# A change to a kernel

A Trainium2 kernel in Tile. Each change is traced through the code before it is run; then its result is given, and at the end why.

## The inputs

From the reference program:

~~~python
D_MODEL = 1024
BATCH = 1
SEQ = 1024
DEPTH = 1
D_HEAD = 64
A_WIDTH = D_MODEL // 4
B_HEADS = (D_MODEL // 2) // D_HEAD
B_WIDTH = B_HEADS * D_HEAD
C_WIDTH = D_MODEL // 4
D_MIX = A_WIDTH + B_WIDTH + C_WIDTH
SPLIT_SIZES = (A_WIDTH, A_WIDTH, A_WIDTH,
               B_WIDTH, B_WIDTH, B_WIDTH,
               C_WIDTH, C_WIDTH)
IN_COLS = sum(SPLIT_SIZES)
DILATED_BRANCHES = ((128, 1), (512, 4), (2048, 16))
BLK = 128
NUM_BUCKETS = 32
MAX_DISTANCE = 2048
SHORT_CONV = 3
CONFORMER_CONV = 31
FFN_CONV = 3
D_FF = ((8 * D_MODEL // 3 + 127) // 128) * 128
EPS = 1e-6
NEG = -1e30
kernel_name = 'hybrid_shortconv_dilatedattn_conformer_trunk'
_drawn_inputs = setup_inputs
def setup_inputs(seed: int = 0) -> dict:
    key = jax.random.key(seed)
    ks = jax.random.split(key, 20)
    f32 = jnp.float32
    def nrm(k, shape, scale):
        return jax.random.normal(k, shape, f32) * scale
    return {
        'x': nrm(ks[0], (BATCH, SEQ, D_MODEL), 1.0),
        'norm_mix_g': 1.0 + nrm(ks[1], (DEPTH, D_MODEL), 0.02),
        'w_in': nrm(ks[2], (DEPTH, D_MODEL, IN_COLS), D_MODEL ** -0.5),
        'conv_a_w': nrm(ks[3], (DEPTH, SHORT_CONV, A_WIDTH), SHORT_CONV ** -0.5),
        'conv_c_w': nrm(ks[4], (DEPTH, CONFORMER_CONV, C_WIDTH), CONFORMER_CONV ** -0.5),
        'conv_c_b': nrm(ks[5], (DEPTH, C_WIDTH), 0.02),
        'ln_c_g': 1.0 + nrm(ks[6], (DEPTH, C_WIDTH), 0.02),
        'ln_c_b': nrm(ks[7], (DEPTH, C_WIDTH), 0.02),
        'out_norm_g': 1.0 + nrm(ks[8], (DEPTH, D_MIX), 0.02),
        'w_out': nrm(ks[9], (DEPTH, D_MIX, D_MODEL), D_MIX ** -0.5),
        'norm_ffn_g': 1.0 + nrm(ks[10], (DEPTH, D_MODEL), 0.02),
        'w_up': nrm(ks[11], (DEPTH, D_MODEL, 2 * D_FF), D_MODEL ** -0.5),
        'conv_f_w': nrm(ks[12], (DEPTH, FFN_CONV, 2 * D_FF), FFN_CONV ** -0.5),
        'w_down': nrm(ks[13], (DEPTH, D_FF, D_MODEL), D_FF ** -0.5),
        'rel_bias': nrm(ks[14], (NUM_BUCKETS, B_HEADS), 0.5),
        'final_g': 1.0 + nrm(ks[15], (D_MODEL,), 0.02),
    }
def setup_inputs(seed=0):
    import zlib
    import numpy as np
    out = dict(_drawn_inputs(seed))
    spreads = {}
    factors = {'conv_c_b': 3.675,
     'ln_c_g': 5.919,
     'ln_c_b': 7.292,
     'out_norm_g': 3.947,
     'norm_ffn_g': 5.157,
     'final_g': 2.867}
    for name, (base, spread) in spreads.items():
        noise = np.random.default_rng([zlib.crc32(name.encode()), seed]).standard_normal(out[name].shape)
        drawn = base * np.exp(spread * noise) if base else spread * noise
        out[name] = __import__('jax').numpy.asarray(drawn.astype(out[name].dtype))
    for name, factor in factors.items():
        out[name] = (out[name] * factor).astype(out[name].dtype)
    return out
~~~

## The kernel

This version passes the check below.

~~~python
from contextlib import ExitStack
import math
import numpy as np
import concourse.bass as bass
import concourse.tile as tile
from concourse import mybir
F32 = mybir.dt.float32
F32R = mybir.dt.float32r
AF = mybir.ActivationFunctionType
ALU = mybir.AluOpType
P = 128
S = 1024
D = 1024
KT = D // P
TT = S // P
NH = 8
DFF = 2816
FT = DFF // P
EPS = 1e-6
NB = 32
MAXD = 2048
L = 1152
OFF = {}
_o = 0
for _n, _w in (("g1", 8), ("gout", 8), ("g2", 8), ("gf", 8), ("cwa", 6), ("cwc", 62),
               ("cbc", 2), ("lng", 2), ("lnb", 2), ("cwf", 3 * 44), ("eps", 1)):
    OFF[_n] = _o
    _o += _w
NPAR = _o
def body(tc, x_t, par, cst, rel, oneh, nlnc, wc, w_cols, wv, w_out, w_up, w_down, out):
    nc = tc.nc
    es = ExitStack()
    V, A, G, T = nc.vector, nc.scalar, nc.gpsimd, nc.tensor
    def pool(name, side=None, space=None, bufs=1):
        kw = dict(name=name, bufs=bufs)
        if space is not None:
            kw["space"] = space
        if side is not None:
            kw["side"] = side
        if space != bass.MemoryType.DRAM:
            kw["reuse_waits"] = "tile"
        cm = tc.tile_pool(**kw)
        return cm, cm.__enter__()
    def close(*cms):
        for cm in cms:
            cm.__exit__(None, None, None)
    PS = bass.MemoryType.PSUM
    ms = tc.manual_schedule(engines={mybir.EngineType.PE})
    ms.__enter__()
    c_dr, dr = pool("dr", space=bass.MemoryType.DRAM)
    c_const, const = pool("const", "left")
    c_w, wp = pool("w", "right")
    def f(ap):
        return ap.bitcast(F32)
    def split(src, hi, lo, lo_eng, g=None):
        if g is None:
            cp = A.copy(hi, src)
            lo_eng.tensor_tensor(out=lo, in0=src, in1=f(hi), op=ALU.subtract)
        else:
            cp = A.activation(out=hi, in_=src, func=AF.Copy, scale=g)
            V.scalar_tensor_tensor(out=lo, in0=src, scalar=g, in1=f(hi), op0=ALU.mult, op1=ALU.subtract)
        return cp
    def load_w(src, pl=None, lo_eng=None):
        pl = pl or wp
        raw = wp.tile([P, 1024], F32, name="w_raw", tag="w_raw", bufs=2)
        nc.sync.dma_start(out=raw, in_=src)
        nb = 2 if pl is wp else 3
        hi = pl.tile([P, 1024], F32R, name="w_hi", tag="w_hi", bufs=nb)
        lo = pl.tile([P, 1024], F32R, name="w_lo", tag="w_lo", bufs=nb)
        split(raw, hi, lo, lo_eng or G)
        return hi, lo
    def mm3(ps, whi, wlo, xhi, xlo, start, stop):
        T.matmul(ps, whi, xhi, start=start, stop=False)
        T.matmul(ps, whi, xlo, start=False, stop=False)
        T.matmul(ps, wlo, xhi, start=False, stop=stop)
    pr = const.tile([P, NPAR], F32, name="pr")
    nc.scalar.dma_start(out=pr, in_=par)
    ident = const.tile([P, P], F32, name="ident")
    ones = const.tile([P, 1], F32, name="ones")
    V.memset(ones, 1.0)
    def col(name, i):
        return pr[:, OFF[name] + i:OFF[name] + i + 1]
    def stat_mm(psum, sq, nt, tag="mm"):
        st = psum.tile([P, 8], F32, name="st_ps", tag=tag)
        for t in range(nt):
            T.matmul(st[:, t:t + 1], sq[:, t * P:(t + 1) * P], ones, start=True, stop=True)
        return st
    def stat_fin(st, scale, eps, nt):
        c = const.tile([P, 8], F32, name="st_c", tag="st_c", bufs=4)
        if eps is None:
            V.tensor_scalar(out=c[:, :nt], in0=st[:, :nt], scalar1=scale, scalar2=None, op0=ALU.mult)
        else:
            V.tensor_scalar(out=c[:, :nt], in0=st[:, :nt], scalar1=scale, scalar2=eps,
                            op0=ALU.mult, op1=ALU.add)
            A.activation(out=c[:, :nt], in_=c[:, :nt], func=AF.Sqrt)
            V.reciprocal(out=c[:, :nt], in_=c[:, :nt])
        return c
    n_scr = [0]
    def bcast_rows(psum, c, nrow, pl, tag="mm"):
        tp = psum.tile([P, P], F32, name="tr_ps", tag=tag)
        T.transpose(out=tp[:nrow, :], in_=c[:, :nrow], identity=ident)
        r = pl.tile([16, P], F32, name="tr_r", tag="tr_r", bufs=2)
        V.tensor_copy(r[:nrow], tp[:nrow, :])
        n_scr[0] += 1
        d = dr.tile([nrow, P], F32, name=f"scr{n_scr[0]}")
        nc.sync.dma_start(out=d, in_=r[:nrow])
        return d
    def row_to(d, dst):
        nc.sync.dma_start(out=dst, in_=d.rearrange("(o a) b -> o (a b)", o=1).broadcast_to([P, S]))
    def bcast(psum, c, dst, tag="mm"):
        row_to(bcast_rows(psum, c, 8, const, tag), dst)
    class Rows:
        def __init__(self, sq, scale):
            self.sq, self.scale = sq, scale
        def sums(self):
            self.ps = mmt("rows")
            for t in range(8):
                T.matmul(self.ps[:, t:t + 1], self.sq[:, t * P:(t + 1) * P], ones, start=True, stop=True)
            self.c = stat_fin(self.ps, self.scale, EPS, 8)
        def rows(self, dst):
            for t in range(8):
                T.matmul(self.ps[:, t * P:(t + 1) * P], self.c[:, t:t + 1].broadcast_to([P, P]), ident,
                         start=True, stop=True)
            A.copy(dst, self.ps)
    c_mm, mm = pool("mm", space=PS, bufs=4)
    def mmt(name):
        return mm.tile([P, 1024], F32, name=name, tag="mm")
    c_y, yp = pool("y", "right")
    yb = [yp.tile([P, S], F32, name=f"yb{i}") for i in range(4)]
    c_x, xp = pool("xg", "right")
    xh, xl = {}, {}
    for k in (4, 5, 6, 7, 0, 1, 2, 3):
        xh[k] = xp.tile([P, S], F32R, name=f"xh{k}")
        xl[k] = xp.tile([P, S], F32R, name=f"xl{k}")
    r1b = xp.tile([P, S], F32, name="r1b")
    c_a0, a0 = pool("a0", "left")
    c_ev, ev = pool("ev", "left")
    yc = [ev.tile([P, S], F32, name=f"yc{i}") for i in range(2)]
    def evt(name):
        return ev.tile([P, 1054], F32, name=name, tag="ev", bufs=6)
    acc = evt("acc")
    grp = [mmt(f"c{i}") for i in range(3)]
    grp_mm = []
    def group(k, hi, lo):
        for i in range(3):
            b = (k % 2) * 384 + i * P
            for h in range(2):
                hs = slice(h * 512, (h + 1) * 512)
                mm3(grp[i][:, hs], hi[:, b:b + P], lo[:, b:b + P], xh[k][:, hs], xl[k][:, hs],
                    k == 0, k == KT - 1)
    for k in range(KT):
        xr = yb[k] if k < 4 else (yc[k - 4] if k < 6 else a0.tile([P, S], F32, name="g", tag="g", bufs=2))
        xs = x_t[k * P:(k + 1) * P, :]
        cuts = [(0, 512), (512, 1024)] if k == 0 else [(0, 1024)]
        a, b = cuts[0]
        nc.sync.dma_start(out=xr[:, a:b], in_=xs[:, a:b])
        if k % 2 == 0:
            raw = wp.tile([P, 1024], F32, name="w_raw", tag="w_raw", bufs=2)
            hi = wp.tile([P, 1024], F32R, name="w_hi", tag="w_hi", bufs=2)
            lo = wp.tile([P, 1024], F32R, name="w_lo", tag="w_lo", bufs=2)
            for q in (k, k + 1):
                b = slice((q - k) * 384, (q - k) * 384 + 384)
                nc.sync.dma_start(out=raw[:, b], in_=wc[q])
                split(raw[:, b], hi[:, b], lo[:, b], G)
                if q == 0:
                    nc.sync.dma_start(out=xr[:, 512:], in_=xs[:, 512:])
        if k == 1:
            nc.scalar.dma_start(out=ident, in_=cst)
        for a, b in cuts:
            split(xr[:, a:b], xh[k][:, a:b], xl[k][:, a:b], V, col("g1", k))
        sq = acc if k == 0 else evt("sq")
        A.activation(out=sq[:, :S], in_=xr, func=AF.Square)
        if k:
            V.tensor_tensor(out=acc[:, :S], in0=acc[:, :S], in1=sq[:, :S], op=ALU.add)
        grp_mm.append((k, hi, lo))
        if k == 5:
            for q in grp_mm:
                group(*q)
            grp_mm = []
        if k == 7:
            r1c = stat_fin(stat_mm(mm, acc, 8), 1.0 / D, EPS, 8)
            r1col = const.tile([P, 8], F32, name="r1col")
            V.tensor_copy(r1col, r1c)
            group(*grp_mm[0])
            bcast(mm, r1col, r1b)
            group(*grp_mm[1])
    hooks = {}
    def proj(i, name):
        hi, lo = load_w(w_cols[i])
        ps = mmt(name)
        for k in range(KT):
            for h in range(2):
                hs = slice(h * 512, (h + 1) * 512)
                ks = slice(k * P, (k + 1) * P)
                mm3(ps[:, hs], hi[:, ks], lo[:, ks], xh[k][:, hs], xl[k][:, hs], k == 0, k == KT - 1)
            for fn in hooks.pop(k, ()):
                fn()
        return ps
    def hook(k, fn):
        hooks.setdefault(k, []).append(fn)
    def stat_hook(sq, scale, eps, k0, k1, then):
        box = {}
        def first():
            box["c"] = stat_fin(stat_mm(mm, sq, 8), scale, eps, 8)
        hook(k0, first)
        hook(k1, lambda: then(bcast_rows(mm, box["c"], 8, const)))
    u = [evt("u0"), None]
    PADC = 30
    def c_val(i, ps):
        G.memset(u[i][:, :PADC], 0.0)
        V.tensor_tensor(out=u[i][:, PADC:PADC + S], in0=ps, in1=r1b, op=ALU.mult)
    def c_gate(i, ps):
        t = evt("gt")
        V.tensor_tensor(out=t[:, :S], in0=ps, in1=r1b, op=ALU.mult)
        A.activation(out=t[:, :S], in_=t[:, :S], func=AF.Sigmoid)
        V.tensor_tensor(out=u[i][:, PADC:PADC + S], in0=u[i][:, PADC:PADC + S], in1=t[:, :S], op=ALU.mult)
    def c_conv(i, taps):
        for j in taps:
            if j == 30:
                A.activation(out=yc[i], in_=u[i][:, PADC:PADC + S], func=AF.Identity,
                             scale=col("cwc", 30 * 2 + i), bias=col("cbc", i))
            else:
                V.scalar_tensor_tensor(out=yc[i], in0=u[i][:, j:j + S], scalar=col("cwc", j * 2 + i), in1=yc[i],
                                       op0=ALU.mult, op1=ALU.add)
    ps_g1 = proj(0, "cg1")
    c_val(0, grp[0])
    c_gate(0, grp[1])
    u[1] = evt("u1")
    c_val(1, grp[2])
    c_gate(1, ps_g1)
    vd = dr.tile([TT, P, NH * P], F32, name="vd")
    vps = [mmt(f"v{i}") for i in range(4)]
    for k in range(KT):
        if k % 2 == 0:
            raw = wp.tile([P, 1024], F32, name="w_raw", tag="w_raw", bufs=2)
            nc.sync.dma_start(out=raw.rearrange("p (b c) -> p b c", b=2),
                              in_=wv[k:k + 2].rearrange("b p c -> p b c"))
            hi = wp.tile([P, 1024], F32R, name="w_hi", tag="w_hi", bufs=2)
            lo = wp.tile([P, 1024], F32R, name="w_lo", tag="w_lo", bufs=2)
            split(raw, hi, lo, G)
        b = slice((k % 2) * 512, (k % 2) * 512 + 512)
        for t in range(TT):
            ts = slice(t * P, (t + 1) * P)
            mm3(vps[t // 2][:, (t % 2) * 512:(t % 2) * 512 + 512],
                xh[k][:, ts], xl[k][:, ts], hi[:, b], lo[:, b], k == 0, k == KT - 1)
    conv = [(i, j) for j in range(30, -1, -1) for i in (0, 1)]
    NFREE = 30
    for i, j in conv[:NFREE]:
        c_conv(i, (j,))
    for t0 in range(0, TT, 2):
        vts = []
        for t in (t0, t0 + 1):
            pv = vps[t0 // 2][:, (t % 2) * 512:(t % 2) * 512 + 512].rearrange("p (h c) -> p h c", c=64)
            vt = ev.tile([P, 8, 2, 64], F32R, name="vt", tag="fr", bufs=6)
            A.activation(out=vt[:, :, 0, :], in_=pv, func=AF.Copy, scale=r1col[:, t:t + 1])
            vts.append((t, pv, vt))
        for t, pv, vt in vts:
            vlast = V.scalar_tensor_tensor(out=vt[:, :, 1, :], in0=pv, scalar=r1col[:, t:t + 1],
                                           in1=f(vt[:, :, 0, :]), op0=ALU.mult, op1=ALU.subtract)
            nc.sync.dma_start(out=vd[t], in_=f(vt.rearrange("p h e c -> p (h e c)")))
    def conv_rest(n):
        with tc.issue_after(vlast.ins):
            for i, j in conv[cpos[0]:cpos[0] + n]:
                c_conv(i, (j,))
        cpos[0] += n
    cpos = [NFREE]
    fs = dr.tile([NH, P, L], F32, name="fs")
    rel_t = evt("rel_t")[:, :P]
    V.memset(rel_t, 0.0)
    nc.scalar.dma_start(out=rel_t[:NB, :NH], in_=rel)
    def strip_load(oq, lo_, w):
        nc.scalar.dma_start(out=oq[:, :w], in_=oneh[:, lo_:lo_ + w])
        nc.scalar.dma_start(out=oq[:NH, 512:512 + w], in_=nlnc[:, lo_:lo_ + w])
    def bias_strip(oq, lo_, w):
        fps = mmt("fps")
        if w < 512:
            strip_load(oq, lo_, w)
        T.matmul(fps[:, :w], rel_t, oq[:, :w], start=True, stop=True)
        V.scalar_tensor_tensor(out=oq[:NH, 512:512 + w], in0=fps[:NH, :w], scalar=-1.0,
                               in1=oq[:NH, 512:512 + w], op0=ALU.mult, op1=ALU.add)
        nc.scalar.dma_start(out=fs[:, :, lo_:lo_ + w],
                            in_=oq[:NH, 512:512 + w].rearrange("h (o l) -> h o l", o=1).broadcast_to([NH, P, w]))
    strip_load(yb[2], 0, 512)
    strip_load(yb[3], 512, 512)
    def sumsq(tiles, pl_tile):
        a = pl_tile("ss_a")
        for i, t in enumerate(tiles):
            if i == 0:
                A.activation(out=a[:, :S], in_=t, func=AF.Square)
            else:
                s = pl_tile("ss_s")
                A.activation(out=s[:, :S], in_=t, func=AF.Square)
                V.tensor_tensor(out=a[:, :S], in0=a[:, :S], in1=s[:, :S], op=ALU.add)
        return a
    qk = [dr.tile([2, P, S], F32, name=f"qk{i}") for i in range(8)]
    def proj_qk(i, pos, tmp=None):
        ps = proj(pos, "qk")
        t = tmp[0] if tmp else evt("qt")
        if i < 4:
            V.scalar_tensor_tensor(out=t[:, :S], in0=ps, scalar=-0.125, in1=r1b, op0=ALU.mult, op1=ALU.mult)
        else:
            V.tensor_tensor(out=t[:, :S], in0=ps, in1=r1b, op=ALU.mult)
        if tmp:
            hi, lo = tmp[1:]
        else:
            hi = ev.tile([P, S], F32R, name="q_hi", tag="fr", bufs=6)
            lo = ev.tile([P, S], F32R, name="q_lo", tag="fr", bufs=6)
        split(t[:, :S], hi, lo, V)
        nc.sync.dma_start(out=qk[i][0], in_=f(hi))
        nc.sync.dma_start(out=qk[i][1], in_=f(lo))
    yd = [dr.tile([2, P, S], F32, name=f"yd{i}") for i in range(4)]
    def a_gate(i):
        t = evt("ah")
        V.tensor_tensor(out=t[:, :S], in0=proj(1 + 3 * i, "ah"), in1=r1b, op=ALU.mult)
        G.tensor_tensor(out=t[:, :S], in0=t[:, :S], in1=r1b, op=ALU.mult)
        return t
    def a_conv(i, t):
        pd = evt("pd")
        G.memset(pd[:, :2], 0.0)
        V.tensor_tensor(out=pd[:, 2:2 + S], in0=proj(2 + 3 * i, "ac"), in1=t[:, :S], op=ALU.mult)
        A.activation(out=t[:, :S], in_=pd[:, 2:2 + S], func=AF.Copy, scale=col("cwa", 2 * 2 + i))
        for j in (1, 0):
            V.scalar_tensor_tensor(out=t[:, :S], in0=pd[:, j:j + S], scalar=col("cwa", j * 2 + i),
                                   in1=t[:, :S], op0=ALU.mult, op1=ALU.add)
        G.tensor_tensor(out=t[:, :S], in0=t[:, :S], in1=r1b, op=ALU.mult)
    def a_out(i, t):
        V.tensor_tensor(out=yb[i], in0=proj(3 + 3 * i, "ab"), in1=t[:, :S], op=ALU.mult)
    conv_rest(7)
    t0 = a_gate(0)
    conv_rest(6)
    hook(3, lambda: bias_strip(yb[2], 0, 512))
    hook(5, lambda: bias_strip(yb[3], 512, 512))
    a_conv(0, t0)
    hook(5, lambda: bias_strip(yb[2], 1024, 128))
    conv_rest(6)
    a_out(0, t0)
    conv_rest(100)
    lna = evt("ln_a")
    V.tensor_tensor(out=lna[:, :S], in0=yc[0], in1=yc[1], op=ALU.add)
    t1 = a_gate(1)
    lnm = evt("ln_m")
    stat_hook(lna, 1.0 / 256, None, 4, 6, lambda d: row_to(d, lnm[:, :S]))
    a_conv(1, t1)
    for i in (0, 1):
        V.tensor_tensor(out=yc[i], in0=yc[i], in1=lnm[:, :S], op=ALU.subtract)
    a = sumsq(yc, evt)
    lnr = evt("ln_r")
    stat_hook(a, 1.0 / 256, EPS, 5, 7, lambda d: row_to(d, lnr[:, :S]))
    a_out(1, t1)
    aa = sumsq(yb[:2], evt)
    def norm(tiles, o, rb):
        for i, t in enumerate(tiles):
            V.scalar_tensor_tensor(out=t, in0=t, scalar=col("gout", o + i), in1=rb[:, :S],
                                   op0=ALU.mult, op1=ALU.mult)
            hi = ev.tile([P, S], F32R, name="q_hi", tag="fr", bufs=6)
            lo = ev.tile([P, S], F32R, name="q_lo", tag="fr", bufs=6)
            split(t, hi, lo, V)
            nc.sync.dma_start(out=yd[o % 4 + i][0], in_=f(hi))
            nc.sync.dma_start(out=yd[o % 4 + i][1], in_=f(lo))
    rba = evt("gn_r")
    stat_hook(aa, 1.0 / 256, EPS, 4, 6, lambda d: row_to(d, rba[:, :S]))
    proj_qk(0, 7)
    for i in (0, 1):
        V.scalar_tensor_tensor(out=yc[i], in0=yc[i], scalar=col("lng", i), in1=lnr[:, :S],
                               op0=ALU.mult, op1=ALU.mult)
        A.activation(out=yc[i], in_=yc[i], func=AF.Silu, bias=col("lnb", i))
    ac = sumsq(yc, evt)
    norm(yb[:2], 0, rba)
    rbc = evt("gn_r")
    stat_hook(ac, 1.0 / 256, EPS, 3, 5, lambda d: row_to(d, rbc[:, :S]))
    proj_qk(4, 8)
    norm(yc, 6, rbc)
    proj_qk(1, 9)
    proj_qk(5, 10, (yb[2], yb[3].bitcast(F32R), yb[2].bitcast(F32R)))
    close(c_ev, c_mm)
    c_a1, a1 = pool("a1", "left")
    pss = {}
    for n, bufs in (("S", 1), ("L", 1), ("T", 2), ("V", 2), ("F", 1)):
        pss[n] = pool("ps" + n, space=PS, bufs=bufs)
    psS, psL, psT, psV, psF = (pss[n][1] for n in "SLTVF")
    def load_head(h):
        j, s = h // 2, (h % 2) * 64
        sa = a0.tile([P, S], F32R, name="sa", tag="sa", bufs=2)
        sb = a0.tile([P, S], F32R, name="sb", tag="sb", bufs=2)
        sm = a0.tile([P, S], F32R, name="sm", tag="sm", bufs=2)
        g = a0.tile([P, S], F32, name="g", tag="g", bufs=2)
        vv = a0.tile([P, TT, P], F32R, name="vv", tag="vv", bufs=2)
        for dst, src in ((sa, qk[j][0:1]), (sb, qk[j][1:2])):
            G.dma_start(out=dst, in_=src[:, s:s + 64, :].broadcast_to([2, 64, S]))
        G.dma_start(out=sm, in_=qk[4 + j][:, s:s + 64, :])
        fv = fs[h].rearrange("p l -> (p l)")[127:127 + P * (L - 1)].rearrange("(p l) -> p l", p=P)
        nc.sync.dma_start(out=g, in_=fv[:, :S])
        G.dma_start(out=vv, in_=vd[:, :, h * P:(h + 1) * P].rearrange("t p c -> p t c"))
        return sa, sb, sm, g, vv
    NPT = 3
    pth = [a1.tile([P, 4 * P], F32R, name=f"pth{i}") for i in range(NPT)]
    ptl = [a1.tile([P, 4 * P], F32R, name=f"ptl{i}") for i in range(NPT)]
    NPZ = 2
    pzh = [a1.tile([P, 4 * P], F32R, name=f"pzh{i}") for i in range(NPZ)]
    pzl = [a1.tile([P, 4 * P], F32R, name=f"pzl{i}") for i in range(NPZ)]
    for t in pzh + pzl:
        V.memset(f(t[:, :P]), 0.0)
    cnt = {"pt": 0, "pz": 0}
    den = [a1.tile([P, 16], F32, name=f"den{j}") for j in range(4)]
    mn = a1.tile([P, 64], F32, name="mn")
    SEG = {0: [256], 1: [256], 2: [384], 3: [512], 4: [512, 256], 5: [512, 256], 6: [512, 384], 7: [512, 512]}
    heads = {0: load_head(0), 1: load_head(1)}
    mark = {}
    def score(h, qi):
        sa, sb, sm, g, _ = heads[h]
        n = (qi + 1) * P
        if qi < 4:
            ps = psS.tile([P, 512], F32, name="s_ps", tag="s_ps")
        else:
            ps = psL.tile([P, 1024], F32, name="l_ps", tag="l_ps")
        o = 0
        for w in SEG[qi]:
            T.matmul(ps[:, o:o + w], sa[:, qi * P:(qi + 1) * P], sm[:, o:o + w], start=True, stop=False)
            T.matmul(ps[:, o:o + w], sb[:, qi * P:(qi + 1) * P], sm[:, o:o + w], start=False, stop=True)
            o += w
        p = a1.tile([P, (qi // 2 + 1) * 256], F32, name=f"p{qi // 2}", tag=f"p{qi // 2}", bufs=2)
        ix = h * 8 + qi
        m0 = 896 - P * qi
        V.tensor_tensor_reduce(out=p[:, :n], in0=ps[:, :n], in1=g[:, m0:m0 + n], op0=ALU.add, op1=ALU.min,
                               scale=1.0, scalar=3e38, accum_out=mn[:, ix:ix + 1])
        dc = (h % 2) * 8 + qi
        mark["exp"] = A.activation(out=p[:, :n], in_=p[:, :n], func=AF.Exp, scale=-1.0, bias=mn[:, ix:ix + 1],
                     accum_out=den[h // 2][:, dc:dc + 1])
        return p
    pvt = {}
    def t_chunk(h, pi, k0):
        p0, p1 = prob.get((h, 2 * pi)), prob.get((h, 2 * pi + 1))
        last = k0 == 2 * pi
        bl = [(p0, k0), (p1, k0)] + ([] if last else [(p0, k0 + 1)]) + [(p1, k0 + 1)]
        tp = psT.tile([P, 512], F32, name="t_ps", tag="t_ps")
        for i, (p, kj) in enumerate(bl):
            T.transpose(out=tp[:, i * P:(i + 1) * P], in_=p[:, kj * P:(kj + 1) * P], identity=ident)
        n = len(bl) * P
        if last:
            i = cnt["pz"] % NPZ
            cnt["pz"] += 1
            th, tl, o = pzh[i], pzl[i], P
        else:
            i = cnt["pt"] % NPT
            cnt["pt"] += 1
            th, tl, o = pth[i], ptl[i], 0
        mark[pi, k0] = A.copy(th[:, o:o + n], tp[:, :n])
        mark["v", pi, k0] = V.tensor_tensor(out=tl[:, o:o + n], in0=tp[:, :n], in1=f(th[:, o:o + n]), op=ALU.subtract)
        return h, pi, k0, th, tl
    def pv_chunk(h, pi, k0, th, tl):
        nk = 2 * pi + 2
        last = k0 == 2 * pi
        if pi % 2 == 0 and k0 == 0:
            pvt[h] = psV.tile([P, 512], F32, name="pv_ps", tag="pv_ps")
        ov = pvt[h][:, (pi % 2) * 256:(pi % 2) * 256 + 256]
        vv = heads[h][4]
        for kj in (k0, k0 + 1):
            w = vv[:, kj, :]
            for ii, t in enumerate((th, tl)):
                if not last:
                    r = t[:, (kj - k0) * 256:(kj - k0) * 256 + 256]
                elif kj == k0:
                    r = t[:, P:3 * P]
                else:
                    z = t[:, :P]
                    r = bass.AP(tensor=z.tensor, offset=z.offset, ap=[z.ap[0], [3 * P, 2], [1, P]])
                T.matmul(ov, w, r, start=(kj == 0 and ii == 0), stop=(kj == nk - 1 and ii == 1))
        if pi % 2 == 1 and last:
            pv = pvt[h]
            s, o = (0, 64) if h % 2 == 0 else (64, 0)
            tmp = a1.tile([P, 512], F32, name="pv_t", tag="pv_t", bufs=2)
            A.copy(tmp[s:s + 64, :], pv[o:o + 64, :])
            hs = slice((pi // 2) * 512, (pi // 2) * 512 + 512)
            V.tensor_tensor(out=yb[h // 2][s:s + 64, hs], in0=pv[s:s + 64, :], in1=tmp[s:s + 64, :], op=ALU.add)
            if pi == 3 and h % 2 == 1:
                finish_pair(h // 2)
    def pair_den(j):
        V.reciprocal(out=den[j], in_=den[j])
        d = bcast_rows(psS, den[j], 16, const, tag="s_ps")
        rb = a1.tile([P, S], F32, name="rden", tag="rden", bufs=1)
        for z in range(2):
            nc.sync.dma_start(out=rb[z * 64:(z + 1) * 64, :],
                              in_=d[z * 8:(z + 1) * 8].rearrange("(o a) b -> o (a b)", o=1).broadcast_to([64, S]))
        return rb
    def finish_pair(j):
        V.tensor_tensor(out=yb[j], in0=yb[j], in1=rden.pop(j), op=ALU.mult)
    rden = {}
    def more_qk():
        for i, pos in ((2, 11), (6, 12), (3, 13), (7, 14)):
            whi, wlo = load_w(w_cols[pos])
            for h in range(2):
                hs = slice(h * 512, (h + 1) * 512)
                ps = psF.tile([P, 512], F32, name="f_ps", tag="f_ps")
                for k in range(KT):
                    ks = slice(k * P, (k + 1) * P)
                    mm3(ps, whi[:, ks], wlo[:, ks], xh[k][:, hs], xl[k][:, hs], k == 0, k == KT - 1)
                    if k < KT - 1:
                        yield 1
                t = a1.tile([P, 512], F32, name="f_t", tag="f_t", bufs=1)
                if i < 4:
                    V.scalar_tensor_tensor(out=t, in0=ps, scalar=-0.125, in1=r1b[:, hs], op0=ALU.mult, op1=ALU.mult)
                else:
                    V.tensor_tensor(out=t, in0=ps, in1=r1b[:, hs], op=ALU.mult)
                hi = a1.tile([P, 512], F32R, name="f_hi", tag="f_hi", bufs=1)
                lo = a1.tile([P, 512], F32R, name="f_lo", tag="f_lo", bufs=1)
                split(t, hi, lo, G)
                nc.sync.dma_start(out=qk[i][0][:, hs], in_=f(hi))
                nc.sync.dma_start(out=qk[i][1][:, hs], in_=f(lo))
                yield 2
    yh, yl = [None] * 8, [None] * 8
    xp2 = []
    later = {}
    AC, BB = (0, 1, 6, 7), (2, 3, 4, 5)
    def load_half(i, pl=None):
        raw = wp.tile([P, 1024], F32, name="w_raw", tag="w_raw", bufs=2)
        nc.sync.dma_start(out=raw[:, :512], in_=w_out[i])
        if pl is not None:
            whi, wlo = pl.tile([P, 512], F32R, name="w3_hi"), pl.tile([P, 512], F32R, name="w3_lo")
        else:
            whi = wp.tile([P, 1024], F32R, name="w_hi", tag="w_hi", bufs=2)
            wlo = wp.tile([P, 1024], F32R, name="w_lo", tag="w_lo", bufs=2)
        mark["w"] = split(raw[:, :512], whi[:, :512], wlo[:, :512], G)
        return whi, wlo
    def out_ac():
        close(c_x)
        later["xp"], px = pool("xp", "right")
        later["yac"], pa = pool("yac", "right")
        for i in AC:
            yh[i] = pa.tile([P, S], F32R, name=f"yh{i}")
            yl[i] = pa.tile([P, S], F32R, name=f"yl{i}")
        for d in range(8):
            xp2.append(px.tile([P, S], F32, name=f"xp{d}"))
        for i in AC:
            for e, t in enumerate((yh[i], yl[i])):
                G.dma_start(out=t, in_=yd[i % 4][e])
            yield 0
        nxt = load_half(0)
        for d in range(8):
            whi, wlo = nxt
            if d < 7:
                nxt = load_half(2 * d + 2)
            with tc.issue_after(mark["w"].ins):
                for q in ((0, 1) if d == 0 else (d + 1,) if d < 7 else ()):
                    nc.scalar.dma_start(out=xp2[q], in_=x_t[q * P:(q + 1) * P, :])
            for h in range(2):
                hs = slice(h * 512, (h + 1) * 512)
                ps = psF.tile([P, 512], F32, name="f_ps", tag="f_ps")
                for n, k in enumerate(AC):
                    ks = slice(n * P, (n + 1) * P)
                    mm3(ps, whi[:, ks], wlo[:, ks], yh[k][:, hs], yl[k][:, hs], n == 0, n == 3)
                    if n < 3:
                        yield 1
                V.tensor_tensor(out=xp2[d][:, hs], in0=ps, in1=xp2[d][:, hs], op=ALU.add)
                yield 2
    def both():
        yield from more_qk()
        yield from out_ac()
    fill = both()
    state = {"credit": 0.0, "cool": 0}
    def slot(rate, cap=2):
        state["credit"] += rate
        if state["cool"]:
            state["cool"] -= 1
            return
        for _ in range(cap):
            if state["credit"] < 1:
                return
            state["credit"] -= 1
            if next(fill, 0) != 1:
                state["cool"] = COOL
                return
    prob = {}
    chunks = [(h, pi, k0) for h in range(NH) for pi in range(4) for k0 in range(0, 2 * pi + 2, 2)]
    LAG, RATE, COOL = 2, 0.82, 1
    due = {}
    for i, (h, pi, k0) in enumerate(chunks):
        if k0 == 0:
            a = 4 if pi == 0 else 3
            due.setdefault(max(i - a, -1), []).append((h, 2 * pi))
            due.setdefault(max(i - a + 1, -1), []).append((h, 2 * pi + 1))
    def emit_scores(i):
        for h, qi in due.get(i, ()):
            prob[h, qi] = score(h, qi)
            if i < 0:
                slot(1)
    emit_scores(-1)
    pend = []
    for i, ch in enumerate(chunks):
        emit_scores(i)
        slot(RATE)
        pend.append(t_chunk(*ch))
        if ch[1:] == (3, 2) and ch[0] % 2 == 1:
            rden[ch[0] // 2] = pair_den(ch[0] // 2)
        slot(RATE)
        if len(pend) > LAG:
            pv_chunk(*pend.pop(0))
        if i % 10 == 3 and 10 < i < 70:
            heads[i // 10 + 1] = load_head(i // 10 + 1)
    for q in pend:
        pv_chunk(*q)
    for _ in fill:
        pass
    close(*(cm for cm, _ in reversed(list(pss.values()))))
    c_mm, mm = pool("mm3", space=PS, bufs=4)
    close(c_a1, c_a0)
    c_h, hp = pool("h2", "left")
    hh_ = [hp.tile([P, S], F32R, name=f"hh{k}") for k in range(KT)]
    hl_ = [hp.tile([P, S], F32R, name=f"hl{k}") for k in range(KT)]
    r2b = hp.tile([P, S], F32, name="r2b")
    c_e3, e3 = pool("e3", "left")
    close(later["yac"])
    c_yb, ybp = pool("ybl", "right")
    rbb = e3.tile([P, S], F32, name="rbb")
    acc2 = e3.tile([P, S], F32, name="acc2")
    for j in range(4):
        yh[2 + j] = ybp.tile([P, S], F32R, name=f"yh{2 + j}")
        yl[2 + j] = ybp.tile([P, S], F32R, name=f"yl{2 + j}")
        g = 3, (2, 6, 6, 6)[j]
        with tc.issue_after(mark[g].ins), tc.issue_after(mark["v", *g].ins):
            split(yb[j], yh[2 + j], yl[2 + j], V, col("gout", 2 + j))
    ssb = None
    for j in range(4):
        s_ = e3.tile([P, S], F32, name="sq2", tag="sq2", bufs=2)
        A.activation(out=s_, in_=yb[j], func=AF.Square)
        if ssb is None:
            ssb = s_
        else:
            V.tensor_tensor(out=ssb, in0=ssb, in1=s_, op=ALU.add)
    x2d = [dr.tile([P, S], F32, name=f"x2d{d}") for d in range(8)]
    def ob_post(d, ps):
        xb = e3.tile([P, S], F32, name="xb2", tag="xb2", bufs=2)
        V.tensor_tensor(out=xb, in0=ps, in1=rbb, op=ALU.mult)
        G.tensor_tensor(out=xb, in0=xb, in1=xp2[d], op=ALU.add)
        nc.sync.dma_start(out=x2d[d], in_=xb)
        split(xb, hh_[d], hl_[d], V, col("g2", d))
        if d == 0:
            A.activation(out=acc2, in_=xb, func=AF.Square)
        else:
            sq = e3.tile([P, S], F32, name="sq2", tag="sq2", bufs=2)
            A.activation(out=sq, in_=xb, func=AF.Square)
            V.tensor_tensor(out=acc2, in0=acc2, in1=sq, op=ALU.add)
    wt, obp = {}, {}
    def ob(d, ns):
        if d not in wt:
            wt[d] = load_half(2 * d + 1, e3 if d == 2 else None)
            obp[d] = mmt("ob")
        for n in ns:
            k = BB[n]
            ks = slice(n * P, (n + 1) * P)
            for h in range(2):
                hs = slice(h * 512, (h + 1) * 512)
                mm3(obp[d][:, hs], wt[d][0][:, ks], wt[d][1][:, ks], yh[k][:, hs], yl[k][:, hs], n == 0, n == 3)
    rb = Rows(ssb, 1.0 / 512)
    ob(0, (0, 1, 2))
    ob(1, (0, 1, 2))
    ob(0, (3,))
    ob(1, (3,))
    ob(2, (0, 1))
    rb.sums()
    ob(2, (2,))
    rb.rows(rbb)
    ob_post(0, obp[0])
    ob_post(1, obp[1])
    ob(2, (3,))
    ob_post(2, obp[2])
    for d in range(3, 8):
        ob(d, (0, 1, 2, 3))
        ob_post(d, obp[d])
    close(c_e3, c_yb, later["xp"], c_y)
    c_act, ap_ = pool("act", "right")
    act = [ap_.tile([P, S], F32, name=f"act{j}") for j in range(FT)]
    c_ea, eap = pool("ea", "right")
    c_u, up = pool("u", "left")
    NU = 2
    ut = [up.tile([P, S + 2], F32, name=f"ut{i}") for i in range(NU)]
    for t in ut:
        G.memset(t[:, :2], 0.0)
    iu = [0]
    def up_mm(ps, w, k):
        for h in range(2):
            hs = slice(h * 512, (h + 1) * 512)
            kk = slice(k * P, (k + 1) * P)
            mm3(ps[:, hs], w[0][:, kk], w[1][:, kk], hh_[k][:, hs], hl_[k][:, hs], k == 0, k == KT - 1)
    def up_post(ps, m):
        t = ut[iu[0] % NU]
        iu[0] += 1
        V.tensor_tensor(out=t[:, 2:], in0=ps, in1=r2b, op=ALU.mult)
        c = up.tile([P, S], F32, name="cv", tag="cv", bufs=2)
        A.activation(out=c, in_=t[:, 2:], func=AF.Copy, scale=col("cwf", 2 * 44 + m))
        for j in (1, 0):
            V.scalar_tensor_tensor(out=c, in0=t[:, j:j + S], scalar=col("cwf", j * 44 + m), in1=c,
                                   op0=ALU.mult, op1=ALU.add)
        return c
    def up_tail(j, pg, pl_):
        cg = up_post(pg, j)
        A.activation(out=cg, in_=cg, func=AF.Silu)
        cv = up_post(pl_, FT + j)
        V.tensor_tensor(out=act[j], in0=cg, in1=cv, op=ALU.mult)
    r2 = Rows(acc2, 1.0 / D)
    for j in range(FT):
        wg, wl_ = load_w(w_up[2 * j]), load_w(w_up[2 * j + 1])
        pg, pl_ = mmt("pg"), mmt("pl")
        if j == 0:
            for ks in (range(4), range(4, 8)):
                for ps, w in ((pg, wg), (pl_, wl_)):
                    for k in ks:
                        up_mm(ps, w, k)
                        if ps is pl_ and k == 4:
                            r2.sums()
                        if ps is pl_ and k == 5:
                            r2.rows(r2b)
        else:
            for k in range(KT):
                up_mm(pg, wg, k)
            if j == 1:
                up_tail(0, *hold)
            for k in range(KT):
                up_mm(pl_, wl_, k)
        if j == 0:
            hold = pg, pl_
        else:
            up_tail(j, pg, pl_)
    close(c_u, c_h, c_mm)
    c_dn, dn = pool("dn", "left")
    c_dp, dps = pool("dps", space=PS)
    LAG = 3
    NBUF = LAG + 1
    def wd_tiles(kt, h):
        hs = slice(h * 512, (h + 1) * 512)
        raw = wp.tile([P, D], F32, name="w_raw", tag="w_raw", bufs=2)
        nc.sync.dma_start(out=raw, in_=w_down[kt * P:(kt + 1) * P, :])
        early = h == 0 and kt < 2
        pl, tg, nb = (wp, "w", 2) if early else (dn, "wd", NBUF)
        wh = pl.tile([P, D], F32R, name=f"{tg}_hi", tag=f"{tg}_hi", bufs=nb)
        wl = pl.tile([P, D], F32R, name=f"{tg}_lo", tag=f"{tg}_lo", bufs=nb)
        split(raw, wh, wl, V if kt % 4 == 3 or early else G)
        pl, nb = (eap, 1) if h == 0 and kt == 0 else (dn, NBUF)
        ah = pl.tile([P, 512], F32R, name="a_hi", tag="a_hi", bufs=nb)
        al = pl.tile([P, 512], F32R, name="a_lo", tag="a_lo", bufs=nb)
        split(act[kt][:, hs], ah, al, G if h == 0 and kt == 1 else V)
        return wh, wl, ah, al
    class Final:
        def __init__(self, h, o, n, pool):
            self.h, self.o, self.n, self.pool = h, o, n, pool
            self.x, self.sq = [], None
            self.acc = dn.tile([P, 512], F32, name="acc3", tag="acc3", bufs=2)
        def post(self, d, ps):
            o, n = self.o, self.n
            t = x3[d][:, o:o + n]
            V.tensor_tensor(out=t, in0=ps[:, o:o + n], in1=t, op=ALU.add)
            if d == 0:
                A.activation(out=self.acc[:, :n], in_=t, func=AF.Square)
            else:
                sq = dn.tile([P, 512], F32, name="sq3", tag="sq3", bufs=2)
                A.activation(out=sq[:, :n], in_=t, func=AF.Square)
                if d < 7:
                    V.tensor_tensor(out=self.acc[:, :n], in0=self.acc[:, :n], in1=sq[:, :n], op=ALU.add)
                self.sq = sq
            if d in self.pool:
                A.activation(out=t, in_=t, func=AF.Copy, scale=col("gf", d))
            self.x.append(t)
        def sums(self, st):
            nt = self.n // P
            for t in range(nt):
                for i, q in enumerate((self.acc, self.sq)):
                    T.matmul(st[:, t:t + 1], q[:, t * P:(t + 1) * P], ones, start=i == 0, stop=i == 1)
            self.c = stat_fin(st, 1.0 / D, EPS, nt)
        def rows(self, rp):
            n = self.n
            for t in range(n // P):
                T.matmul(rp[:, t * P:(t + 1) * P], self.c[:, t:t + 1].broadcast_to([P, P]), ident,
                         start=True, stop=True)
            self.r3 = dn.tile([P, 512], F32, name="r3", tag="r3", bufs=2)
            A.copy(self.r3[:, :n], rp[:, :n])
        def store(self):
            o, n = self.o + self.h * 512, self.n
            for d in range(8):
                t, r = self.x[d], self.r3[:, :n]
                if d in self.pool:
                    G.tensor_tensor(out=t, in0=t, in1=r, op=ALU.mult)
                else:
                    V.scalar_tensor_tensor(out=t, in0=t, scalar=col("gf", d), in1=r, op0=ALU.mult, op1=ALU.mult)
                nc.sync.dma_start(out=out[d * P:(d + 1) * P, o:o + n], in_=t)
    fin = None
    for h in range(2):
        parts = ((0, 512),) if h == 0 else ((0, 256), (256, 256))
        first, last_ = ((0,), (FT - 1,)) if h == 0 else ((0, FT - LAG), (FT - LAG - 1, FT - 1))
        hs = slice(h * 512, (h + 1) * 512)
        ps = {}
        tiles = {}
        def dmm(d, kt, o=0, n=512):
            if d not in ps:
                ps[d] = dps.tile([P, 512], F32, name=f"d_ps{d}", tag=f"d_ps{d}")
            wh, wl, ah, al = tiles[kt]
            ds = slice(d * P, (d + 1) * P)
            mm3(ps[d][:, o:o + n], wh[:, ds], wl[:, ds], ah[:, o:o + n], al[:, o:o + n], kt in first, kt in last_)
        for kt in range(FT - LAG):
            tiles[kt] = wd_tiles(kt, h)
            for d in range(7):
                dmm(d, kt)
            if kt == 0 and fin is not None:
                p7 = dps.tile([P, 512], F32, name="st3", tag="d_ps7")
                fin.sums(p7)
            if kt == 1 and fin is not None:
                fin.rows(p7)
                fin.store()
            if kt == LAG - 1:
                for q in range(kt + 1):
                    dmm(7, q)
            elif kt >= LAG:
                dmm(7, kt)
        for kt in range(FT - LAG, FT):
            tiles[kt] = wd_tiles(kt, h)
        x3 = [dn.tile([P, 512], F32, name=f"x3_{d}", tag=f"x3_{d}") for d in range(8)]
        for d in range(8):
            nc.sync.dma_start(out=x3[d], in_=x2d[d][:, hs])
        if h:
            for d in range(8):
                V.tensor_tensor(out=x3[d], in0=ps[d], in1=x3[d], op=ALU.add)
        for pt, (o, n) in enumerate(parts):
            cur = Final(h, o, n, range(8) if h and not pt else (2, 5))
            for d in range(8):
                for kt in range(FT - LAG, FT):
                    dmm(d, kt, o, n)
                cur.post(d, ps[d])
                if pt and d == 2:
                    fin.sums(ps[0])
                if pt and d == 4:
                    fin.rows(ps[1])
                    fin.store()
            if pt:
                cur.sums(ps[0])
            fin = cur
    fin.rows(ps[1])
    fin.store()
    close(c_dp, c_dn, c_ea, c_act, c_w, c_const, c_dr)
    ms.__exit__(None, None, None)
def _consts():
    d = 1023 - np.arange(L)
    dd = np.maximum(d, 0)
    me = NB // 2
    big = me + (np.log(np.maximum(dd, 1) / me) / math.log(MAXD / me) * (NB - me)).astype(np.int64)
    bucket = np.where(dd < me, dd, np.minimum(big, NB - 1))
    oneh = np.zeros((P, L), np.float32)
    oneh[bucket, np.arange(L)] = 1.0
    c = ((d <= 128).astype(int) + ((d % 4 == 0) & (d <= 512)) + (d % 16 == 0)) * (d >= 0)
    nl = np.where(c > 0, -np.log(np.maximum(c, 1)), 1e30).astype(np.float32)
    return oneh, np.ascontiguousarray(np.broadcast_to(nl, (NH, L)))
def _layout(x, norm_mix_g, w_in, conv_a_w, conv_c_w, conv_c_b, ln_c_g, ln_c_b, out_norm_g, w_out,
            norm_ffn_g, w_up, conv_f_w, w_down, rel_bias, final_g):
    asc = np.ascontiguousarray
    def cols(v):
        v = np.asarray(v)
        n = v.shape[-1] // P
        return v.reshape(-1, n, P).transpose(2, 0, 1).reshape(P, -1)
    par = np.concatenate([cols(a) for a in (norm_mix_g[0], out_norm_g[0], norm_ffn_g[0], final_g, conv_a_w[0],
                                            conv_c_w[0], conv_c_b[0], ln_c_g[0], ln_c_b[0], conv_f_w[0])] + [np.full((P, 1), EPS, np.float32)], axis=1)
    def tiles(w):
        n = w.shape[1] // P
        return w.reshape(KT, P, n, P).transpose(2, 1, 0, 3).reshape(n, P, KT * P)
    wi = np.asarray(w_in[0])
    t = tiles(wi)
    first = np.concatenate([wi[:, 2304:2432], wi[:, 2560:2688], wi[:, 2432:2560]], axis=1).reshape(KT, P, 384)
    order = [21] + [0, 4, 2, 1, 5, 3] + [6, 10, 7, 11, 8, 12, 9, 13]
    wu = tiles(np.asarray(w_up[0]))
    wu = wu.reshape(2, FT, P, 1024).transpose(1, 0, 2, 3).reshape(2 * FT, P, 1024)
    oneh, nlnc = _consts()
    wo = tiles(np.asarray(w_out[0])).reshape(KT, P, KT, P)[:, :, [0, 1, 6, 7, 2, 3, 4, 5], :]
    wo = wo.reshape(KT, P, 2, 512).transpose(0, 2, 1, 3).reshape(2 * KT, P, 512)
    return [asc(np.asarray(x)[0].T), asc(par), np.eye(P, dtype=np.float32), asc(rel_bias), oneh, nlnc,
            asc(first), asc(t[order]), asc(wi[:, 1792:2304].reshape(KT, P, 512)),
            asc(wo), asc(wu), asc(w_down[0])]
def kernel(**inputs):
    import concourse.bacc as bacc
    from concourse.bass_utils import run_bass_kernel_spmd
    arrs = _layout(**{k: np.asarray(v) for k, v in inputs.items()})
    nc = bacc.Bacc("TRN2", target_bir_lowering=False, num_devices=1)
    arrays, aps = {}, []
    for i, a in enumerate(arrs):
        arrays[f"in{i}"] = a
        aps.append(nc.dram_tensor(f"in{i}", a.shape, mybir.dt.from_np(a.dtype), kind="ExternalInput").ap())
    aps.append(nc.dram_tensor("out_0_dram", (D, S), F32, kind="ExternalOutput").ap())
    with tile.TileContext(nc, schedule_with_timeline_sim=True) as tc:
        body(tc, *aps)
    r = run_bass_kernel_spmd(nc, [arrays], core_ids=[0])
    return np.ascontiguousarray(r.results[0]["out_0_dram"].T)[None]
~~~

## The check

Each version is built for the chip and then run in the instruction-level simulator with its race detector on. The run must end, and the outputs must be finite and agree with the reference within bounds. A version can fail by a data race, a semaphore race, a deadlock, NaN or inf, wrong values, a read of memory that it has not written, or a refusal by the build. The simulator fills memory that was never written with NaN and refuses most reads of bytes that still belong to an earlier tile. Tile gives a tile its slot at its first write; tiles of one tag take their slots in the order in which the code first writes them, while other ready work may be reordered; a deadlock over slots is found when the kernel is built.

## Change 1, to the kernel above

~~~diff
--- before.py
+++ after.py
@@ -184,7 +184,7 @@
             group(*grp_mm[0])
             bcast(mm, r1col, r1b)
             group(*grp_mm[1])
-    hooks = {}
+    hooks, step = {}, [0]
     def proj(i, name):
         hi, lo = load_w(w_cols[i])
         ps = mmt(name)
@@ -193,11 +193,12 @@
                 hs = slice(h * 512, (h + 1) * 512)
                 ks = slice(k * P, (k + 1) * P)
                 mm3(ps[:, hs], hi[:, ks], lo[:, ks], xh[k][:, hs], xl[k][:, hs], k == 0, k == KT - 1)
-            for fn in hooks.pop(k, ()):
+            for fn in hooks.pop(step[0], ()):
                 fn()
+            step[0] += 1
         return ps
     def hook(k, fn):
-        hooks.setdefault(k, []).append(fn)
+        hooks.setdefault(step[0] + k, []).append(fn)
     def stat_hook(sq, scale, eps, k0, k1, then):
         box = {}
         def first():
@@ -338,16 +339,6 @@
     lna = evt("ln_a")
     V.tensor_tensor(out=lna[:, :S], in0=yc[0], in1=yc[1], op=ALU.add)
     t1 = a_gate(1)
-    lnm = evt("ln_m")
-    stat_hook(lna, 1.0 / 256, None, 4, 6, lambda d: row_to(d, lnm[:, :S]))
-    a_conv(1, t1)
-    for i in (0, 1):
-        V.tensor_tensor(out=yc[i], in0=yc[i], in1=lnm[:, :S], op=ALU.subtract)
-    a = sumsq(yc, evt)
-    lnr = evt("ln_r")
-    stat_hook(a, 1.0 / 256, EPS, 5, 7, lambda d: row_to(d, lnr[:, :S]))
-    a_out(1, t1)
-    aa = sumsq(yb[:2], evt)
     def norm(tiles, o, rb):
         for i, t in enumerate(tiles):
             V.scalar_tensor_tensor(out=t, in0=t, scalar=col("gout", o + i), in1=rb[:, :S],
@@ -357,20 +348,37 @@
             split(t, hi, lo, V)
             nc.sync.dma_start(out=yd[o % 4 + i][0], in_=f(hi))
             nc.sync.dma_start(out=yd[o % 4 + i][1], in_=f(lo))
-    rba = evt("gn_r")
-    stat_hook(aa, 1.0 / 256, EPS, 4, 6, lambda d: row_to(d, rba[:, :S]))
+    def row(name, d):
+        r = evt(name)
+        row_to(d, r[:, :S])
+        return r
+    def ln_center(d):
+        m = row("ln_m", d)
+        for i in (0, 1):
+            V.tensor_tensor(out=yc[i], in0=yc[i], in1=m[:, :S], op=ALU.subtract)
+        stat_hook(sumsq(yc, evt), 1.0 / 256, EPS, HK[2], HK[3], ln_scale)
+    def ln_scale(d):
+        r = row("ln_r", d)
+        for i in (0, 1):
+            V.scalar_tensor_tensor(out=yc[i], in0=yc[i], scalar=col("lng", i), in1=r[:, :S],
+                                   op0=ALU.mult, op1=ALU.mult)
+            A.activation(out=yc[i], in_=yc[i], func=AF.Silu, bias=col("lnb", i))
+        stat_hook(sumsq(yc, evt), 1.0 / 256, EPS, HK[4], HK[5], lambda d: todo.append((yc, 6, row("gn_c", d))))
+    def do_norm():
+        while todo:
+            norm(*todo.pop())
+    todo = []
+    HK = (6, 8, 7, 9, 8, 10, 4, 6)
+    stat_hook(lna, 1.0 / 256, None, HK[0], HK[1], ln_center)
+    a_conv(1, t1)
+    a_out(1, t1)
+    stat_hook(sumsq(yb[:2], evt), 1.0 / 256, EPS, HK[6], HK[7], lambda d: todo.append((yb[:2], 0, row("gn_a", d))))
     proj_qk(0, 7)
-    for i in (0, 1):
-        V.scalar_tensor_tensor(out=yc[i], in0=yc[i], scalar=col("lng", i), in1=lnr[:, :S],
-                               op0=ALU.mult, op1=ALU.mult)
-        A.activation(out=yc[i], in_=yc[i], func=AF.Silu, bias=col("lnb", i))
-    ac = sumsq(yc, evt)
-    norm(yb[:2], 0, rba)
-    rbc = evt("gn_r")
-    stat_hook(ac, 1.0 / 256, EPS, 3, 5, lambda d: row_to(d, rbc[:, :S]))
+    do_norm()
     proj_qk(4, 8)
-    norm(yc, 6, rbc)
+    do_norm()
     proj_qk(1, 9)
+    do_norm()
     proj_qk(5, 10, (yb[2], yb[3].bitcast(F32R), yb[2].bitcast(F32R)))
     close(c_ev, c_mm)
     c_a1, a1 = pool("a1", "left")
~~~

### Trace

1. Hunks in order.
   - `hooks, step = {}, [0]` adds a running step counter.
   - `proj` pops `hooks.pop(step[0], ())` and then does `step[0] += 1`; `hook` stores under `step[0] + k`.
   - The third hunk removes `lnm`, `lnr`, the two `stat_hook` calls beside them, `a` and `aa`.
   - The fourth hunk removes `rba`, `rbc`, `ac`, the inline layer-norm scaling and the direct `norm` calls. It adds `row`, `ln_center`, `ln_scale`, `do_norm`, `todo` and `HK`.
   - Touched: tag "ev" (6 slots), tag "mm" (4 slots of two banks), "st_c" (4), "tr_r" (2), "fr" (6), DRAM scratch, `yc`, `yb[0:2]`. No shape or pool size changes.

2. Step numbers of the existing hooks. `proj(0)` covers steps 0 to 7 and `a_gate(0)` 8 to 15. `hook(3, ...)` and `hook(5, ...)` are then registered at step 16, giving 19 and 21, inside `a_conv(0)` (16 to 23). The third strip registers at 24 and lands on 29, inside `a_out(0)` (24 to 31). These are the same k positions 3, 5 and 5 as before. The strips finish before `yb[2]` and `yb[3]` become temporaries in `proj_qk(5, ...)`.

3. Step numbers of the new chain. `a_gate(1)` is 32 to 39, so registration is at 40.
   - `HK[0], HK[1]` = 6, 8 give 46 and 48. Step 46 is in `a_conv(1)` (40 to 47); step 48 is k = 0 of `a_out(1)` (48 to 55).
   - `ln_center` runs inside step 48, before the increment, so 7 and 9 give 55 and 57.
   - After `a_out(1)` the yb statistic registers at 56 with 4, 6: 60 and 62.
   - `ln_scale` runs at 57, so 8 and 10 give 65 and 67.
   - `proj_qk(0)` is 56 to 63, `proj_qk(4)` 64 to 71, `proj_qk(1)` 72 to 79.

   Is any hook stranded or registered under a step already popped? All offsets are positive and the largest key is 67, below 72. The popped list is detached from the dictionary, so appending during its iteration hits other keys. Every hook fires once.

4. Names and closures. `HK` and `todo` are assigned before the first `stat_hook(lna, ...)`, and `ln_scale` is defined before `ln_center` can run at 48. Each `stat_hook` has its own `box`, written at its first key and read at its second. Removed names `lnm`, `lnr`, `rba`, `rbc`, `aa`, `ac` have no later reader. The later `a = 4 if pi == 0 else 3` assigns its own `a`.

5. Values of the layer norm. `lna` is the sum of `yc[0]` and `yc[1]` after `conv_rest(100)`. At 48 `ln_center` subtracts the mean row, then squares `yc`. At 57 `ln_scale` multiplies by `lng` and the reciprocal root, applies Silu with `lnb`, and squares the result. The order mean, variance, scale, Silu, sum of squares is that of the removed lines, with scale 1/256 and `EPS` in the same places. It closes.

6. Does each `norm` see its data? `todo` holds `(yb[:2], 0, gn_a)` from step 62, so the first `do_norm()` after step 63 handles it. The second follows step 71 and holds `(yc, 6, gn_c)` from 67. The third finds an empty list. The sum of squares of `yb[:2]` is formed after `a_out(1, t1)` in the code, hence after `yb[1]` is written, and before `norm` scales it. `yd[o % 4 + i]` gives 0, 1 and 2, 3, which `out_ac` reads as `yd[i % 4]` for i in 0, 1, 6, 7. All four are stored.

7. Tag "ev". First writes in code order from here: `lna`, `ah`, `pd`, `ln_m`, `ss_a`, `ss_s` (all three at 48), `ss_a2`, `ss_s2` (yb, after 55), `ln_r`, `ss_a3`, `ss_s3` (57), `gn_a` (62), `qt0`, `gn_c` (67), `qt4`, `qt1`. `u0`, `u1`, `rel_t`, `ah0`, `pd0` precede them.

   Could a tile need a slot whose holder is last read later in the code? With six slots a tile must be finished before the sixth tile after it is written.
   - `ah` is held through `a_out(1)`, after 55; meanwhile `pd`, `ln_m`, `ss_a`, `ss_s` are written: four.
   - `lna` ends at 46, after two.
   - `ss_a` ends at 55, after one (`ss_s`).
   - `ss_a2` ends at 60, after `ss_s2`, `ln_r`, `ss_a3`, `ss_s3`: four.
   - `ss_a3` ends at 65, after `ss_s3`, `gn_a`, `qt0`: three.
   - `gn_a` ends in the first `do_norm()`, after one (`qt0`).
   - `u0` and `u1` end in `conv_rest(100)`, before `lna`; after `u0` come at most `u1`, a `gt`, `rel_t`, `ah0`, `pd0`: five.

   No slot wait points forward in the code.

8. Tag "mm", four slots. Order: `ps5`, st(46), `ps6`, tr(48), st(55), `ps7`, tr(57), st(60), tr(62), `ps8`, st(65), tr(67), `ps9`. Does a projection wait on itself? `ps6` is read by the `yb[1]` multiply after 55, with tr(48) and st(55) between: two. `ps7` is read for `qt0` after 63, with tr(57), st(60), tr(62) between: three, so `ps7` plus these makes exactly four and fits. st(60) and tr(62) cannot be blocked, since tr(48) and st(55) are consumed by copies and `stat_fin` on earlier code. `ps8` then has the `ps7` slot or a drained one; `qt0` needs only earlier steps. It closes.

9. TensorE keeps program order under the manual schedule. At 55 it waits for `ss_a`, which depends on the row built from the transpose at 48, already issued. At 57 it waits for `stat_fin` of 55, at 65 for squares depending on 57. Each wait looks backward. On the sync queue a row load may hold up a weight load, yet the row depends only on a transpose of the current or an earlier projection, whose weights were requested at that projection's start.

10. Small rings. `st_c` tiles live 46–48, 55–57, 60–62, 65–67, so at most one at a time against four slots. `tr_r` holds one until its scratch store. "fr" takes two per `proj_qk` and four per `norm`, each freed by its store. Each `scr` is a new DRAM tile named by `n_scr`, still four of them.

11. PSUM rules. The statistic at 55 comes after the last matmul of `ps6`, and its `start=True` writes sit in a separate tile with its own banks. The Trainium skill's PSUM page says a starting matmul clears bits over its whole bank on the quadrants that it writes, so sharing a bank and quadrant with an open accumulation would lose sums. `mmt` and `st_ps` each take a whole slot, so the clears at 46, 57, 60 and 65 leave the open projection alone.

12. Ordering of `yc` and `yb`. Subtract, square, scale, Silu, square and norm are traced accesses to the same tiles, written in that order, so Tile orders them across VectorE and ScalarE. `row` is written by DMA into a fresh tile before its reader. Operand kinds match the removed lines.

13. Weighing. No stranded hook, forward slot wait, unwritten read or changed arithmetic appears. The riskiest new access is the yb statistic's transpose at 62, with `ps7` open and the mm ring at four tiles; it closes because tr(48) and st(55), whose slots it and st(60) can take, are drained by earlier work. The forecast is a pass.

Verdict before the run: it passes the check (chance of passing: 92 in 100).

### Result

The version passed the check.

## Why change 1 passed

A near version read memory that it had not written, or went out of bounds:

~~~text
RuntimeError: Attempt to read data for sbuf tensor ln_m_1020 (id: 101) accessed memory that's potentially conflicting with
  - u1_428 (line 140, 
~~~

From that version to this one:

~~~diff
--- before.py
+++ after.py
@@ -340,14 +340,4 @@
     V.tensor_tensor(out=lna[:, :S], in0=yc[0], in1=yc[1], op=ALU.add)
     t1 = a_gate(1)
-    lnm = evt("ln_m")
-    stat_hook(lna, 1.0 / 256, None, 6, 8, lambda d: row_to(d, lnm[:, :S]))
-    a_conv(1, t1)
-    for i in (0, 1):
-        V.tensor_tensor(out=yc[i], in0=yc[i], in1=lnm[:, :S], op=ALU.subtract)
-    a = sumsq(yc, evt)
-    lnr = evt("ln_r")
-    stat_hook(a, 1.0 / 256, EPS, 9, 11, lambda d: row_to(d, lnr[:, :S]))
-    a_out(1, t1)
-    aa = sumsq(yb[:2], evt)
     def norm(tiles, o, rb):
         for i, t in enumerate(tiles):
@@ -359,18 +349,35 @@
             nc.sync.dma_start(out=yd[o % 4 + i][0], in_=f(hi))
             nc.sync.dma_start(out=yd[o % 4 + i][1], in_=f(lo))
-    rba = evt("gn_r")
-    stat_hook(aa, 1.0 / 256, EPS, 4, 6, lambda d: row_to(d, rba[:, :S]))
+    def row(name, d):
+        r = evt(name)
+        row_to(d, r[:, :S])
+        return r
+    def ln_center(d):
+        m = row("ln_m", d)
+        for i in (0, 1):
+            V.tensor_tensor(out=yc[i], in0=yc[i], in1=m[:, :S], op=ALU.subtract)
+        stat_hook(sumsq(yc, evt), 1.0 / 256, EPS, HK[2], HK[3], ln_scale)
+    def ln_scale(d):
+        r = row("ln_r", d)
+        for i in (0, 1):
+            V.scalar_tensor_tensor(out=yc[i], in0=yc[i], scalar=col("lng", i), in1=r[:, :S],
+                                   op0=ALU.mult, op1=ALU.mult)
+            A.activation(out=yc[i], in_=yc[i], func=AF.Silu, bias=col("lnb", i))
+        stat_hook(sumsq(yc, evt), 1.0 / 256, EPS, HK[4], HK[5], lambda d: todo.append((yc, 6, row("gn_c", d))))
+    def do_norm():
+        while todo:
+            norm(*todo.pop())
+    todo = []
+    HK = (6, 8, 7, 9, 8, 10, 4, 6)
+    stat_hook(lna, 1.0 / 256, None, HK[0], HK[1], ln_center)
+    a_conv(1, t1)
+    a_out(1, t1)
+    stat_hook(sumsq(yb[:2], evt), 1.0 / 256, EPS, HK[6], HK[7], lambda d: todo.append((yb[:2], 0, row("gn_a", d))))
     proj_qk(0, 7)
-    for i in (0, 1):
-        V.scalar_tensor_tensor(out=yc[i], in0=yc[i], scalar=col("lng", i), in1=lnr[:, :S],
-                               op0=ALU.mult, op1=ALU.mult)
-        A.activation(out=yc[i], in_=yc[i], func=AF.Silu, bias=col("lnb", i))
-    ac = sumsq(yc, evt)
-    norm(yb[:2], 0, rba)
-    rbc = evt("gn_r")
-    stat_hook(ac, 1.0 / 256, EPS, 4, 6, lambda d: row_to(d, rbc[:, :S]))
+    do_norm()
     proj_qk(4, 8)
-    norm(yc, 6, rbc)
+    do_norm()
     proj_qk(1, 9)
+    do_norm()
     proj_qk(5, 10, (yb[2], yb[3].bitcast(F32R), yb[2].bitcast(F32R)))
     close(c_ev, c_mm)
~~~

The easiest break was reading a broadcast row before the code that fills it. With the running counter, `a_gate(1)` ends at step 39, so `HK[0]`, `HK[1]` = 6, 8 give steps 46 and 48. Step 48 lies in `a_out(1, t1)`, after all of `a_conv(1, t1)`.

In the near version the 6, 8 hook was the same, but the subtraction `in1=lnm[:, :S]` stood directly after `a_conv(1, t1)`. It was therefore emitted at step 48's start, before the hook that runs `row_to(d, lnm[:, :S])`. The `ln_m` tile was read with no earlier write, and the message names `ln_m_1020` over memory that `u1_428` had used. Its other rows were filled in time: `lnr` at 59, `rba` at 62 and `rbc` at 70, each before its reader.

Here `m = row("ln_m", d)` emits the load and returns the tile, and the subtraction follows it inside `ln_center`. The scaling in `ln_scale` follows its own `row` the same way. `norm` takes its row from `todo`, filled at 62 and 67, before the `do_norm()` calls after steps 63 and 71. The rule comes from the code order and the message: a tile's first write must be emitted before its first read.

On a chip. No chip run of this version is shown, and a pass in the simulator leaves that open.

The trace in hindsight. The forecast was right. Steps 3 and 12 decided it: hook 48 falls in `a_out(1)`, and `row` fills a fresh tile before its reader. Step 13 ranked another place, the transpose at 62, as riskiest. Its word "new" is false there: before the change, `stat_hook(aa, 1.0 / 256, EPS, 4, 6, ...)` already put that transpose at k = 6 of `proj_qk(0, 7)`.

Step 7 is false in "u1, a `gt`, `rel_t`, `ah0`, `pd0`: five": both `c_gate` calls write a `gt`, so six tiles follow `u0`. Its rule that a tile must finish "before the sixth tile after it is written" is therefore false too: `u0` is still read in `conv_rest(100)`, and freed `gt` slots can serve.

Step 10 is false in "two per `proj_qk`": `proj_qk(5, ...)` takes none. Step 11's "46, 57, 60 and 65" mixes two kinds: the statistics are at 46, 55, 60 and 65, the transposes at 48, 57, 62 and 67. The pass settles the slot doubts, since a deadlock over slots is found when the kernel is built.

To carry over. When a change moves hooks to later projections, compute the step at which each hook writes its tile and check that every reader is emitted after it, or emit the reader inside the hook.
